# A change to a kernel

A Trainium2 kernel in raw Bass. Each change is traced through the code before it is run; then its result is given, and at the end why.

## The inputs

From the reference program:

~~~python
D_MODEL = 1024
BATCH = 1
SEQ = 512
DEPTH = 2
CTX_LEN = 256
GRID_W = 64
HEAD_DIM = 64
NA_HEADS = 6
NA_KR = 8
NA_KW = 16
NA_QB = 16
NA_SPAN = NA_QB + NA_KW
SWA_HEADS = 6
SWA_KV_HEADS = 2
SWA_WINDOW = 128
SWA_BLOCK = 128
FNET_GROUPS = 4
FNET_GROUP_DIM = 64
NA_WIDTH = NA_HEADS * HEAD_DIM
SWA_WIDTH = SWA_HEADS * HEAD_DIM
SWA_KV_WIDTH = SWA_KV_HEADS * HEAD_DIM
FNET_WIDTH = FNET_GROUPS * FNET_GROUP_DIM
D_MIX = NA_WIDTH + SWA_WIDTH + FNET_WIDTH
D_IN = 3 * NA_WIDTH + SWA_WIDTH + 2 * SWA_KV_WIDTH + FNET_WIDTH
IN_SPLITS = (NA_WIDTH, 2 * NA_WIDTH, 3 * NA_WIDTH, 3 * NA_WIDTH + SWA_WIDTH,
             3 * NA_WIDTH + SWA_WIDTH + SWA_KV_WIDTH, 3 * NA_WIDTH + SWA_WIDTH + 2 * SWA_KV_WIDTH)
D_FF = 256 * ((8 * D_MODEL // 3 + 255) // 256)
N_SUB = 3
N_MOD = 3 * N_SUB
MACARON_WEIGHT = 0.5
ROPE_BASE = 10000.0
RMS_EPS = 1e-6
NEG_INF = -1e30
CHUNK = 64
N_META = 16
EPS = 1e-6
N_EVEN = (DEPTH + 1) // 2
N_ODD = DEPTH // 2
CONV_W = 4
LRU_WIDTH = D_MODEL
def setup_inputs(seed=0):
    out = dict(first_inputs(seed))
    for name, value in second_inputs(seed + 1).items():
        if name != "x":
            out[name + "_2"] = value
    return out
def setup_inputs(seed=0):
    import zlib
    import numpy as np
    out = dict(_drawn_inputs(seed))
    spreads = {}
    factors = {'g_pre': 7.904,
     'g_post': 8.0,
     'na_rpb': 8.0,
     'swa_sink': 8.0,
     'lru_b_a_2': 25.487,
     'lru_b_x_2': 12.716,
     'ssd_d_2': 17.777,
     'odd_norm_2': 2.676,
     'ssd_conv_b_2': 3.334,
     'ssd_norm_2': 3.876}
    for name, (base, spread) in spreads.items():
        noise = np.random.default_rng([zlib.crc32(name.encode()), seed]).standard_normal(out[name].shape)
        drawn = base * np.exp(spread * noise) if base else spread * noise
        out[name] = __import__('jax').numpy.asarray(drawn.astype(out[name].dtype))
    for name, factor in factors.items():
        out[name] = (out[name] * factor).astype(out[name].dtype)
    return out
~~~

## The kernel

This version passes the check below. Parts that the changes do not touch are left out, as marked.

~~~python
from contextlib import ExitStack, contextmanager
import numpy as np
import concourse.bass as bass
from concourse import mybir
F32 = mybir.dt.float32
F32R = mybir.dt.float32r
ALU = mybir.AluOpType
ACT = mybir.ActivationFunctionType
AX_X = mybir.AxisListType.X
P = 128
D = 1024
DT = D // P
SEQ = 512
# ... lines 14 to 18 left out
DEPTH = 2
# ... lines 20 to 22 left out
S_PARTS = [(0, 2), (2, 4), (6, 4), (10, 4), (14, 4), (18, 4)]
S_UNITS = 4 + 4 * len(S_PARTS)
RUN = 4
RUNS = len(S_PARTS) - 1
PRODUCTS = 7 * RUN
N_MOD = 9
HD = 64
# ... lines 30 to 36 left out
NA_KEYS = [(0, 1), (0, 1, 2), (1, 2, 3), (2, 3)]
NA_TILES = [(0, 0), (0, 1), (1, 0), (1, 1), (1, 2), (3, 2), (3, 3)]
NA_BIAS = [0, 2, 2, 5]
SB_W = 1344
PRIME = 4
BF16 = mybir.dt.bfloat16
MOD_TILES = N_MOD * DT
MOD_FIRST = 2 * DT
MOD_DVE = 9
# ... lines 46 to 56 stand in the diff
        before = [[(m, p - 1)] if p else [] for m in (3, 4)]
        if p < RUN - 1:
            order += [(1, p)] + before[0] + [(7, p)] + before[1] + [(6, p), (2, p), (5, p)]
        else:
            order += [(1, p)] + before[0] + [(6, p)] + before[1] + [(5, p), (7, p), (3, p), (2, p), (4, p)]
    return order
ORDER = run_order()
AT = {mp: n for n, mp in enumerate(ORDER)}
PURE = {1: (0, 0), 2: (0, 1), 4: (1, 1)}
SUM_BANK = {3: 6, 6: 6, 5: 7, 7: 7}
def sum_step(m, p):
    return AT[m, p] - {5: 6, 6: 4, 7: 5 if p < RUN - 1 else 4, 3: 6}[m]
# ... lines 69 to 101 left out
def build(nc, xT, ctxT, metaT, const, masks, condb, condc, modw, wu, wg, rpb, rope, four, four_c, gatew, kept, out, stop=99):
    NU = wu.shape[0]
    BASE = 16512
    at = [BASE]
    def place(name, shape, dt, offset=None):
        size = 4 * int(np.prod(shape[1:]))
        if offset is None:
# ... lines 109 to 116 left out
    G4 = place("hidden_parts4", [P, 2, 4, T1], F32R, a_arena)
# ... lines 118 to 120 left out
    X12 = place("h_sums", [P, 2, 2, 4, T1 // 2], F32R, BASE)
    MOD0 = place("mod_first", [P, 4, D], F32, a_arena)
    MOD0B = place("mod_first_b", [P, 5, D], F32, a_arena + 49664)
    MODP = place("mod_first_k", [P, MOD_FIRST - MOD_DVE, DT, P], F32, BASE + DT * TOT * 4)
# ... lines 125 to 129 left out
    Y = place("y_tok", [P, T1 // P, D], F32)
    VB = place("normed", [P, DT, T1], F32, a_y)
# ... lines 132 to 141 left out
    TS = place("silu_gate", [P, 2, T1], F32, a_t + 6144)
    V = place("to_split", [P, 2, T1], F32, a_t)
# ... lines 144 to 150 left out
    MODW = place("mod_ring", [P, 2, D], F32, a_t + 12288)
    JUNK = place("mod_products", [P, D], BF16, a_t + 20480)
# ... lines 153 to 183 left out
    XS = place("ssd_x", [P, DT, T2], F32, a_arena + 16896)
    BC = place("ssd_bc", [P, 4, T2], F32, a_arena + 33792)
# ... lines 186 to 214 left out
    PS = nc.alloc_psum_tensor("psum", [P, 4, 1024], F32)
# ... lines 216 to 239 left out
    w_hi, w_split, unit_done = sem("w_hi"), sem("w_split"), sem("unit_done")
    silu_ready, psum_read = sem("silu_ready"), sem("psum_read")
    v_ready, v_hi, v_split = sem("v_ready"), sem("v_hi"), sem("v_split")
# ... lines 243 to 247 left out
    bank_done, bank_read = sem("y_bank_done"), sem("y_bank_read")
# ... lines 249 to 252 left out
    normed_ready, hsum_ready, hsum_hi, hsum_split = sem("normed_ready"), sem("h_sum_ready"), sem("h_sum_hi"), sem("h_sum_split")
# ... lines 254 to 298 left out
        for hi, (a, z) in enumerate(post):
# ... lines 300 to 312 left out
    for idx, sub in enumerate(subs):
# ... lines 314 to 366 left out
    def bank(b, w=SEQ, rows=P):
        return PSF[0:rows, b * SEQ:b * SEQ + w]
# ... lines 369 to 378 left out
    def normed(i, j):
        return VB[:, 4 * i:4 * i + 4, HT * j:HT * j + HT]
# ... lines 381 to 392 left out
    def sum_bank(m):
        return bank(SUM_BANK[m]).rearrange("p (k c) -> p k c", k=4)
# ... lines 395 to 402 left out
    def att_steps(sub):
        both = sub["T"] == T1
        steps = []
        for ot in range(6):
            na = ot < 3
            for t in range(6 if both else 4):
                st = dict(ot=ot, t=t, na=na, q=(ot if na else 6 + ot - 3), k=(3 + ot if na else 9),
                          vcol=[2 * ot * HD, 2 * ot * HD + HD] if na else [384, 384 + HD],
                          sink=None if na else ot - 3, first=t in (0, 4), last=t in (3, 5), end=t == (5 if both else 3),
# ... lines 412 to 416 left out
                st.update(tr=2 + (len(st["tt"]) == 5), tr0=sum(x["tr"] for x in steps))
# ... lines 418 to 423 left out
    with nc.Block() as block:
        @block.sync
        def _(sp):
            def mod_first(t):
                dst = mod0(t) if t < MOD_DVE else MODP[:, t - MOD_DVE].rearrange("p k m -> p (k m)")
                sp.dma_start(dst, modw[t]).then_inc(mod0_in[t], 16)
# ... lines 430 to 433 left out
            def pair_load(r):
                if r >= 3:
                    P_, unit = (r - 3) // 2, (r - 3) % 2
                    g, p = P_ // RUN, P_ % RUN
                    sp.wait_ge(wsum_ready, 4 * RUN * g + max(SUM_N[m, p] for m in ((7, 6, 3) if unit == 0 else (7, 5))))
                    sp.wait_ge(block_low_pure, 3 * RUN * g + max(LOW_PURE_N[m, p] for m in ((1, 2) if unit == 0 else (4,))))
# ... lines 440 to 451 left out
            def fast_loads(u, sub):
                fo, b = sub["fo"], sub["in"]
                first, out0, per_pair, per_out = MOD_PLAN[fo]
                tiles = iter(range(mod_first_of(fo), mod_first_of(fo + 1)))
                def mods(n):
                    for _, t in zip(range(n), tiles):
                        mod_load(t)
# ... lines 459 to 464 left out
                mods(first + 1)
                w_load(u + 2)
                w_load(u + 3)
                r = 2 * RUN * RUNS * fo
                end_r = r + 2 * RUN * RUNS
                w_load(u + 4)
                sp.wait_ge(unit_done, b["u"] + 3)
# ... lines 472 to 475 left out
                mods(out0)
                u += 6
                for g in range(RUNS):
                    for p in range(RUN):
# ... lines 480 to 482 left out
                                r += 1
                            if p == 0:
                                w_load(u + x)
                        mods(per_pair)
                    w_load(u + 2)
                    if g == RUNS - 1:
                        sp.wait_ge(product_done, PRODUCTS * RUNS * (fo + 1))
                        x_load(fo, 0, 2)
                    w_load(u + 3)
# ... lines 492 to 498 stand in the diff
            def x_load(fo, k0, k1):
                for k in range(k0, k1):
                    if fo:
                        sp.dma_start(XT[:, k], kept[:, k * TOT:(k + 1) * TOT]).then_inc(x_back, 16)
                    else:
                        sp.dma_start(XT[:, k, META:META + SEQ], xT[:, k]).then_inc(x_back, 16)
                        sp.dma_start(XT[:, k, META + SEQ:TOT], ctxT[:, k]).then_inc(x_back, 16)
                        sp.dma_start(XT[:, k, 0:META], metaT[:, k]).then_inc(x_back, 16)
            sp.dma_start(CBC[:].rearrange("p a n -> p (a n)"), condb).then_inc(cond_in, 16)
# ... lines 508 to 521 left out
            for idx, sub in enumerate(subs):
                if sub["fo"] is not None:
# ... lines 524 to 530 left out
        def _(pool):
            def low_part(u, s, i=0):
                pool.wait_ge(w_hi, u + 1)
                pool.tensor_tensor(SPL[:, s % 2, 1], RAW[:, s % 2], SPL[:, s % 2, 0].bitcast(F32),
                                   ALU.subtract).then_inc(w_split, 1)
# ... lines 536 to 543 left out
            for sub in subs:
                if sub["fo"] is None:
# ... lines 546 to 548 left out
                for x in range(2):
                    pool.wait_ge(w_hi, start + x + 3)
                    pool.tensor_tensor(W2[x][:, 1], RAW[:, x], W2[x][:, 0].bitcast(F32), ALU.subtract).then_inc(w_split, 1)
                low_parts(start + 4, 4)
                u = start + 8
                for g in range(RUNS):
# ... lines 555 to 558 left out
        def _(act):
            step = Chain(act, act_step)
            def high_part(u0, i, j):
                u = u0 + j
                if u >= n_units:
                    return
                act.wait_ge(raw_in[u % 2], (i * 2 + (u // 2 + 1)) * 16)
                if u >= 2:
                    act.wait_ge(unit_done, i * 4 + (u - 1))
                act.activation(SPL[:, u % 2, 0], RAW[:, u % 2], ACT.Copy).then_inc(w_hi, 1)
            def split_high(dst, src, e):
                act.wait_ge(v_ready, e + 1)
                act.activation(dst, src, ACT.Copy).then_inc(v_hi, 1)
            def squares(src, T, sq, wait=None):
                for m in range(DT):
# ... lines 574 to 576 left out
                    act.activation(SQ[:, m % 2, 0:T], src(m), ACT.Square).then_inc(sq_ready, 1)
            def root(pair, T, ready, count):
                n = T // P
                act.wait_ge(ready, count)
                ins = act.activation(ST[:, 1, 0:n], PS[:, pair % 4, 0:n], ACT.Sqrt, scale=1.0 / D, bias=col("eps"))
                if T % P:
                    ins = act.activation(ST[0:T % P, 1, n:n + 1], PS[0:T % P, pair % 4, n:n + 1], ACT.Sqrt, scale=1.0 / D,
                                         bias=col("eps", 0, 1, T % P))
                ins.then_inc(root_ready, 1)
            def entry_root(sub, hi):
                a, z = sub["halves"][hi]
# ... lines 588 to 590 left out
            def entry_squares(sub, before=None):
                for hi, (a, z) in enumerate(sub["halves"]):
                    for m in range(DT):
                        if before is not None:
                            act.wait_ge(resid_ready, before["xr"] + 8 * hi + m + 1)
                        act.activation(SQE[:, m, a:z], XT[:, m, META + a:META + z], ACT.Square).then_inc(esq_ready, 1)
                        if hi == 0 and m == DT - 1 and before is not None or hi == 1 and m == 2 and before is None:
                            entry_root(sub, 0)
            def pre_apply(sub, e0):
                l, s = sub["l"], sub["s"]
                for hi, (a, z) in enumerate(sub["halves"]):
                    for k in range(DT):
                        act.wait_ge(v_ready, e0 + 8 * hi + k + 1)
                        src = V[:, k % 2, a:z] if sub["fo"] is None else VB[:, k, a:z]
                        act.activation(H[:, 0, k, a:z], src, ACT.Identity, bias=mod_col(l, 3 * s, k, int(a >= SEQ))).then_inc(v_hi, 1)
                        if hi == 0 and k == 1:
                            entry_root(sub, 1)
            def ffn(sub, b):
                T = sub["T"]
                u, e, silu = b["u"], b["e"] + 16, b["silu"]
                for part, (f0, nf) in enumerate(F_PARTS):
                    with act.Fori(0, nf // 2) as i:
                        for j in range(4):
                            act.wait_ge(unit_done, i * 4 + (u + j + 1))
                            high_part(u, i, j + 2)
                            if j < 2:
                                act.wait_ge(v_ready, i * 2 + (e + j - 1))
                                act.activation(TS[:, j, 0:T], PS[:, (u + j) % 4, 0:T], ACT.Silu).then_inc(silu_ready, 1)
                            else:
                                split_high(G[:, 0, bass.ds(i * 2 + (j - 2), 1), 0:T].rearrange("p a t -> p (a t)"),
                                           V[:, j - 2, 0:T], i * 2 + (e + j - 2))
                    u += 2 * nf
                    e += nf
                    silu += nf
                    if part < len(F_PARTS) - 1:
                        out_units(u)
                    else:
                        last_out_units(sub, u)
                    u += 8
            def fast_ffn(sub, b):
                T, l, s, fo = sub["T"], sub["l"], sub["s"], sub["fo"]
                u, e = b["u"], b["e"] + 16
                if fo == 2:
                    act.wait_ge(product_done, PRODUCTS * RUNS * fo)
                    act.wait_ge(wsum_ready, 4 * RUN * RUNS * fo)
                    act.wait_ge(block_low_pure, 3 * RUN * RUNS * fo)
# ... lines 637 to 677 stand in the diff
                    if n < 4:
                        act.wait_ge(unit_done, u + 3 + n // 2)
                    else:
                        act.wait_ge(product_done, base + n - 3)
                    if m in PURE:
                        act.wait_ge(*raw_wait(g, p, PURE[m][0]))
                        src = raw_half(g, p, *PURE[m])
                    else:
                        act.wait_ge(wsum_ready, 4 * RUN * g + SUM_N[m, p])
                        src = sum_bank(m)
                    act.activation(w_block(n, 0), src, ACT.Copy).then_inc(block_hi, 1)
                def kept(n, dst, p, signal, free):
                    act.wait_ge(product_done, base + n + 1)
                    if free > 0:
                        act.wait_ge(signal, free)
                    act.activation(dst[:], bank(c_bank(p, "Q"), HT), ACT.Copy).then_inc(kept_ready, 1)
# ... lines 694 to 699 stand in the diff
                    if 1 <= q <= PRODUCTS:
                        m, p = ORDER[q - 1]
                        P_ = pair_of(g, p)
                        if m == 1:
                            kept(q - 1, KEPT_A, p, silu11_ready, P_)
                        if m == 6:
                            kept(q - 1, KEPT_B[p % 2], p, pair_v, 2 * P_ - 2)
                        if m == 5:
                            kept(q - 1, KEPT_D, p, pair_v, 2 * P_ - 1)
                        if m == 3:
                            act.wait_ge(product_done, base + q)
                            act.activation(TS[:, 0, HT:T1], bank(c_bank(p, "Q"), HT), ACT.Silu).then_inc(silu12_ready, 1)
                    for p in range(RUN):
                        P_ = pair_of(g, p)
                        if q == AT[2, p] + 2:
# ... lines 715 to 717 left out
                            act.activation(TS[:, 0, 0:HT], KEPT_A[:], ACT.Silu).then_inc(silu11_ready, 1)
                        if q == AT[4, p] + 3:
                            act.wait_ge(pair_v, 2 * P_ + 2)
                            act.activation(G4[:, 0, p], V[:, 0], ACT.Copy).then_inc(pair_hi, 1)
            def out_units(u):
                with act.Fori(0, 2) as i:
                    for j in range(4):
                        act.wait_ge(unit_done, i * 4 + (u + j + 1))
                        high_part(u, i, j + 2)
            def last_out_units(sub, u, J=4):
                T, b = sub["T"], sub["in"]
                ys, yb = b["ys"], sub["yb"]
                def y_square(t, a, z, part):
# ... lines 731 to 733 left out
                    act.activation(SQ[:, ys % 2, 0:z - a], Y[:, t, a:z], ACT.Square, accum_out=ST[:, part, t:t + 1]).then_inc(ysq_ready, 1)
                    ys += 1
                act.preload_act_table_set("sqrt_and_others")
                for j in range(2 * J - 1):
                    act.wait_ge(unit_done, u + j + 1)
                    high_part(u, 0, j + 2)
                    if j in ((4, 5) if J == 4 else (1,)):
                        for t in range((j - 4) * (T // 256), (j - 3) * (T // 256)) if J == 4 else range(T // P):
                            act.wait_ge(bank_read, yb + t + 1)
                            y_square(t, 0, SEQ, 0)
                for hi, (a, z) in enumerate(sub["post"]):
                    for t in range(a // P, z // P):
                        act.wait_ge(bank_read, yb + T // P + t + 1)
# ... lines 747 to 750 left out
                act.wait_ge(unit_done, u + 2 * J)
                high_part(u, 0, 2 * J + 1)
            def mix(sub, b):
# ... lines 754 to 761 left out
                for j in range(16):
                    act.wait_ge(unit_done, u + j + 1)
                    high_part(u, 0, j + 2)
                for r in range(4):
                    act.wait_ge(four_a_s, 4 * mx + r + 1)
                    act.activation(FA[:, r, 0:T], PS[:, r, 0:T], ACT.Copy).then_inc(four_ev, 1)
                for r in range(2):
                    split_high(H[:, 0, 6 + r, 0:T], V[:, r, 0:T], e + r)
# ... lines 770 to 779 left out
                for i in range(-1, N + 2):
                    if i + 1 < N:
# ... lines 782 to 786 left out
                        act.activation(SB[:, a % 3, :, 1 + w:1 + w + CTX], row2(PSF[:, 2 * SEQ:4 * SEQ])[:, :, 0:CTX], ACT.Copy,
                                       scale=QSCALE).then_inc(s_ctx, 1)
                    if 0 <= i < N:
                        st, a = steps[i], a0 + i
                        w = st["w"] + CTX
                        lo = 0 if st["sink"] is not None else 1
# ... lines 793 to 800 left out
                    if 0 <= i - 1 < N:
# ... lines 802 to 805 left out
                        for x in range(2):
                            act.wait_ge(s_tr, tr0 + st["tr0"] + x + 1)
                            act.activation(PT[:, x, 0:min(w, SEQ)], bank(4 + x, min(w, SEQ)), ACT.Copy).then_inc(s_trc, 1)
                        if st["tr"] == 3:
                            act.wait_ge(s_tr, tr0 + st["tr0"] + 3)
                            act.activation(PT[:, :, SEQ:SEQ + P], row2(bank(6, 2 * P)), ACT.Copy).then_inc(s_trc, 1)
# ... lines 812 to 816 left out
            def unit_steps(u, n):
                for j in range(n):
                    act.wait_ge(unit_done, u + j + 1)
                    high_part(u, 0, j + 2)
                    yield j
            def even_layer():
# ... lines 823 to 832 left out
                for j in unit_steps(u, 8):
                    if j >= 2:
                        act.wait_ge(conv_done, j - 1)
                    act.activation(pad_row(j), two(u + j), ACT.Copy).then_inc(pad_ready, 1)
                u += 8
                act.wait_ge(conv_done, 8)
                for g in range(4):
                    for t in range(2):
# ... lines 841 to 844 left out
                        for x, (dst, bias) in enumerate(((GR, "lru_ba"), (GI, "lru_bx"))):
                            act.activation(row2(dst[:, t]), twop(2 * (m % 2) + x), ACT.Sigmoid, bias=col(bias, m)).then_inc(gate_read, 1)
# ... lines 847 to 857 left out
                for j in unit_steps(u, 8):
                    act.wait_ge(v_ready, e + j - 1)
                    act.activation(row2(TG[:, j % 2]), two(u + j), ACT.Silu).then_inc(silu_ready, 1)
# ... lines 861 to 874 left out
                for j in unit_steps(u, 12):
                    act.wait_ge(conv_done, 8 + j - 1)
                    act.activation(pad_row(j), two(u + j), ACT.Copy).then_inc(pad_ready, 1)
# ... lines 878 to 881 left out
                for j in unit_steps(u, 8):
                    act.activation(row2(Z[:, j]), two(u + j), ACT.Silu).then_inc(silu_ready, 1)
                u += 8
                act.activation(IDS[:, 0], col("ident", 0, P), ACT.Copy)
                act.activation(IDS[:, 1], col("ssd_mask", 0, P), ACT.Copy).then_inc(ssd_const, 1)
# ... lines 887 to 893 left out
                for i, (a, z) in enumerate(SSD_TILES):
# ... lines 895 to 898 left out
                    act.activation(BTOK[0:R, i], t[:, 2:4], ACT.Copy).then_inc(cb_read, 1)
# ... lines 900 to 928 left out
            def xbc_silu(j):
                act.wait_ge(conv_done, 8 + j + 1)
                dst = XS[:, j] if j < 8 else BC[:, j - 8]
                act.activation(dst, CV[:, j % 2], ACT.Silu).then_inc(xbc_ready, 1)
            def odd_layer():
# ... lines 934 to 940 left out
                for j in unit_steps(u + 24, 8):
                    act.activation(SG[:, j], PS[:, (u + 24 + j) % 4, 0:SEQ], ACT.Silu).then_inc(silu_ready, 1)
                act.preload_act_table_set("natural_log_exp_and_others")
                act.activation(IDM[:, 0], col("ident", 0, P), ACT.Copy).then_inc(sb_const, 1)
                act.activation(IDM[:, 1], col("sb_mask", 0, P), ACT.Copy).then_inc(sb_const, 1)
# ... lines 946 to 991 left out
            act.activation(PRM[:, 13:14], col("ones"), ACT.Copy).then_inc(pad_ready, PRIME)
            for i, s in enumerate((silu_ready, v_hi, sq_ready)):
                act.activation(PRM[:, i:i + 1], col("ones"), ACT.Copy).then_inc(s, PRIME)
# ... lines 995 to 1022 left out
        def _(dve):
# ... lines 1024 to 1027 left out
            def low_split(dst, src, hi, e):
                dve.wait_ge(v_hi, e + 1)
                dve.wait_ge(v_ready, e + 1)
                dve.tensor_tensor(dst, src, hi.bitcast(F32), ALU.subtract).then_inc(v_split, 1)
# ... lines 1032 to 1044 left out
            def pre(sub, b):
                l, s, e = sub["l"], sub["s"], b["e"]
                tiles = [(hi, a, z, k) for hi, (a, z) in enumerate(sub["halves"]) for k in range(DT)]
                def low(i):
                    hi, a, z, k = tiles[i]
                    dve.wait_ge(v_hi, e + i + 1)
                    dve.wait_ge(v_ready, e + i + 1)
                    dve.scalar_tensor_tensor(H[:, 1, k, a:z], normed_tile(sub, k, a, z), mod_col(l, 3 * s, k, int(a >= SEQ)),
                                             H[:, 0, k, a:z].bitcast(F32), ALU.add, ALU.subtract).then_inc(v_split, 1)
                for i, (hi, a, z, k) in enumerate(tiles):
# ... lines 1055 to 1058 left out
                    dve.scalar_tensor_tensor(normed_tile(sub, k, a, z), XT[:, k, META + a:META + z],
                                             mod_col(l, 3 * s + 1, k, int(a >= SEQ)),
                                             PS[:, 2, SEQ * hi:SEQ * hi + z - a], ALU.mult, ALU.mult).then_inc(v_ready, 1)
# ... lines 1062 to 1078 left out
            def post(sub, b, after):
                l, s = sub["l"], sub["s"]
                if sub["fo"] is not None:
                    dve.wait_ge(x_back, 16 * DT * (3 + sub["fo"]))
                for g, (hi, a, z, ms, bk) in enumerate(sub["groups"]):
                    dve.wait_ge(yt_ready, b["yt"] + g + 1)
                    for x, m in enumerate(ms):
# ... lines 1086 to 1092 left out
                        if after is not None and hi == 0 and m in (3, 5, 7):
                            entry_pair(after, m // 2 - 1)
                        if after is not None and hi == 0 and m == 7:
                            entry_pair(after, 3)
                        if after is not None and hi == 1 and m == 5:
                            entry_recip(after, 0)
            def y_add(T, t, i, u, bd, first, J=4):
                y = Y[:, t, SEQ * i:SEQ * i + SEQ] if isinstance(i, int) else Y[:, t, bass.ds(i * SEQ, SEQ)]
                if t < T // P - 1:
                    dve.wait_ge(bank_done, i * (T // P - 1) + (bd + t + 1))
                else:
                    dve.wait_ge(unit_done, i * J + (u + J))
                if first:
                    return dve.tensor_copy(y, bank(t))
                return dve.tensor_tensor(y, y, bank(t), ALU.add)
            def out_units(u, T, first, yb, bd):
                dve.wait_ge(bank_read, yb)
                with dve.Fori(0, 2) as i:
                    for t in range(T // P):
                        y_add(T, t, i, u, bd, first).then_inc(bank_read, 1)
            def last_out_units(sub, u, first, J=4):
                T = sub["T"]
                dve.wait_ge(bank_read, sub["yb"])
                for t in range(T // P):
                    y_add(T, t, 0, u, sub["bd"], first, J).then_inc(bank_read, 1)
            def last_half(sub, u, first, J=4):
                T = sub["T"]
                for t in range(T // P):
                    y_add(T, t, 1, u, sub["bd"], first, J).then_inc(bank_read, 1)
# ... lines 1122 to 1124 left out
            def mod_half(t, c):
# ... lines 1126 to 1129 left out
                dst = JUNK[:] if c == 0 else MODW[:, d % 2]
                return dve.scalar_tensor_tensor(dst, MODW[:, d % 2], 1.0, CBC[:, c], ALU.mult, ALU.mult, accum_out=MODS[:, t, c:c + 1])
            def mod_tiles(tiles, n):
                for _, t in zip(range(n), tiles):
                    mod_half(t, 0)
                    mod_half(t, 1).then_inc(mod_used, 1)
# ... lines 1136 to 1148 left out
            def ffn(sub, b):
                T = sub["T"]
                u, e, silu = b["u"], b["e"] + 16, b["silu"]
                yb, bd = b["yb"], b["bd"]
                for part, (f0, nf) in enumerate(F_PARTS):
                    with dve.Fori(0, nf // 2) as i:
                        for j in range(2):
                            dve.wait_ge(unit_done, i * 4 + (u + j + 3))
                            dve.wait_ge(silu_ready, i * 2 + (silu + j + 1))
                            dve.wait_ge(v_hi, i * 2 + (e + j - 1))
                            dve.wait_ge(v_split, i * 2 + (e + j - 1))
                            dve.tensor_tensor(V[:, j, 0:T], TS[:, j, 0:T], PS[:, (u + j + 2) % 4, 0:T],
                                              ALU.mult).then_inc(v_ready, 1)
                            g = [G[:, x, bass.ds(i * 2 + j, 1), 0:T].rearrange("p a t -> p (a t)") for x in range(2)]
                            low_split(g[1], V[:, j, 0:T], g[0], i * 2 + (e + j))
                    u += 2 * nf
                    e += nf
                    silu += nf
                    if part < len(F_PARTS) - 1:
                        out_units(u, T, part == 0, yb, bd)
                    else:
                        last_out_units(sub, u, False)
                        u_last = u
                    yb += 2 * (T // P)
                    bd += 2 * (T // P - 1)
                    u += 8
                last_half(sub, u_last, False)
            def fast_ffn(sub, b):
                T, fo = sub["T"], sub["fo"]
                u, e, silu, yb, bd = b["u"], b["e"] + 16, b["silu"], b["yb"], b["bd"]
# ... lines 1179 to 1201 stand in the diff
                def head(g):
                    for m, p in SUM_ORDER:
                        if sum_step(m, p) < -2:
                            w_sum(g, m, p)
                dve.wait_ge(hsum_split, 4 * fo + 4)
                dve.wait_ge(v_split, e + 2)
# ... lines 1208 to 1225 stand in the diff
                last_out_units(sub, u, False, 2)
                dve.wait_ge(mod_used, mod_first_of(fo + 1))
                for done in MOD_FINISH[fo]:
                    finish_mods(*done)
                last_half(sub, u, False, 2)
            def w_sum(g, m, p):
                x = sum_bank(m)
                before = [mp for mp in SUM_ORDER[:SUM_N[m, p] - 1] if SUM_BANK[mp[0]] == SUM_BANK[m]]
                if before or g:
                    dve.wait_ge(block_low_sum, 4 * RUN * g + (LOW_SUM_N[before[-1]] if before else 0))
                if m == 7:
                    dve.wait_ge(*raw_wait(g, p, 0))
                    dve.wait_ge(*raw_wait(g, p, 1))
                    ins = dve.tensor_tensor(x, raw_half(g, p, 0, 0), raw_half(g, p, 1, 0), ALU.subtract)
# ... lines 1240 to 1242 left out
                if m == 6:
                    dve.wait_ge(*raw_wait(g, p, 0))
                    dve.wait_ge(wsum_ready, 4 * RUN * g + SUM_N[5, p])
                    ins = dve.tensor_tensor(x, sum_bank(5), raw_half(g, p, 0, 0), ALU.subtract)
                if m == 3:
                    dve.wait_ge(wsum_ready, 4 * RUN * g + SUM_N[6, p])
                    ins = dve.tensor_tensor(x, raw_half(g, p, 0, 1), x, ALU.subtract)
                ins.then_inc(wsum_ready, 1)
            def w_step(g, q):
                if q + 3 < PRODUCTS:
# ... lines 1253 to 1255 left out
                    src = raw_half(g, p, *PURE[m]) if m in PURE else sum_bank(m)
                    dve.tensor_tensor(w_block(n, 1), src, w_block(n, 0).bitcast(F32), ALU.subtract)\
# ... lines 1258 to 1261 left out
            def head_steps(g):
                for q in (-3, -2):
                    w_step(g, q)
            def fast_run(g, tiles, per_pair):
                base = PRODUCTS * g
                held = {}
                for q in range(-1, PRODUCTS + 5):
                    for p in range(RUN):
                        P_ = pair_of(g, p)
                        a, b_, d = KEPT_A[:], KEPT_B[p % 2][:], KEPT_D[:]
                        c22_step = max(AT[5, p], AT[7, p]) + 2
                        if q == c22_step:
                            dve.wait_ge(kept_ready, 3 * P_ + 3)
                            dve.wait_ge(product_done, base + AT[7, p] + 1)
                            dve.tensor_tensor(d, d, bank(c_bank(p, "R"), HT), ALU.add).then_inc(c22_ready, 1)
                        if q == AT[2, p] + 1:
                            dve.wait_ge(kept_ready, 3 * P_ + 1)
                            dve.wait_ge(product_done, base + AT[2, p] + 1)
                            dve.tensor_tensor(a, a, bank(c_bank(p, "P"), HT), ALU.add).then_inc(c11_ready, 1)
                        if q == AT[4, p] + 1:
                            dve.wait_ge(kept_ready, 3 * P_ + 2)
                            dve.wait_ge(product_done, base + AT[4, p] + 1)
                            dve.tensor_tensor(b_, b_, bank(c_bank(p, "R"), HT), ALU.add).then_inc(c21_ready, 1)
                    w_step(g, q)
                    for p in range(RUN):
                        P_ = pair_of(g, p)
                        c22_step = max(AT[5, p], AT[7, p]) + 2
                        if q == max(AT[3, p] + 2, c22_step + 1):
                            dve.wait_ge(silu12_ready, P_ + 1)
                            dve.wait_ge(c22_ready, P_ + 1)
                            if P_ > 0:
                                dve.wait_ge(pair_hi, P_)
                                dve.wait_ge(pair_split, P_)
                            dve.tensor_tensor(V[:, 0, HT:T1], TS[:, 0, HT:T1], KEPT_D[:], ALU.mult).then_inc(pair_v, 1)
                        if q == AT[4, p] + 2:
                            dve.wait_ge(silu11_ready, P_ + 1)
                            dve.wait_ge(c21_ready, P_ + 1)
                            dve.tensor_tensor(V[:, 0, 0:HT], TS[:, 0, 0:HT], KEPT_B[p % 2][:], ALU.mult).then_inc(pair_v, 1)
                        if q == AT[4, p] + 4:
                            dve.wait_ge(pair_hi, P_ + 1)
                            dve.wait_ge(pair_v, 2 * P_ + 2)
                            dve.tensor_tensor(G4[:, 1, p], V[:, 0], G4[:, 0, p].bitcast(F32), ALU.subtract).then_inc(pair_split, 1)
                        if per_pair and q == AT[1, p] + 2:
                            held[p] = next(tiles)
                            mod_half(held[p], 0)
                        if per_pair and q == AT[1, p] + 4:
                            mod_half(held[p], 1).then_inc(mod_used, 1)
            def mix(sub, b):
                T, l = sub["T"], sub["l"]
                u, e, a0, mx = b["u"], b["e"] + 16, b["att"], b["mix"]
                for j in range(10):
                    dve.wait_ge(unit_done, u + j + 1)
# ... lines 1314 to 1322 left out
                def value_features(j):
                    dve.wait_ge(unit_done, u + j + 1)
# ... lines 1325 to 1354 left out
                for r in range(2):
                    dve.wait_ge(four_b_s, 2 * mx + r + 1)
                    v_free(e + r)
                    dve.tensor_copy(V[:, r, 0:T], PS[:, r, 0:T]).then_inc(v_ready, 1)
# ... lines 1359 to 1363 left out
                for i in range(-1, N + 3):
# ... lines 1365 to 1401 left out
                    if 0 <= i - 2 < N and steps[i - 2]["last"]:
# ... lines 1403 to 1415 left out
                        if st["end"]:
                            dve.memset(PRM[:, 14:15], 0.0).then_inc(v_ready, 1)
# ... lines 1418 to 1423 left out
            def pre_plain(q, un, T, gain, e):
                rstd(q)
                dve.wait_ge(rb_ready, q + 1)
                for k in range(DT + 1):
                    if k < DT:
                        v_free(e + k)
                        dve.scalar_tensor_tensor(V2[:, k % 2], XT[:, k, 0:T2], col(gain, k), PS[:, (un + 3) % 4, 0:T2],
                                                 ALU.mult, ALU.mult).then_inc(v_ready, 1)
# ... lines 1432 to 1455 left out
            def even_layer():
# ... lines 1457 to 1484 left out
                for j in range(9):
                    if j < 8:
                        dve.wait_ge(silu_ready, SI2 + j + 1)
                        v_free(e + j)
                        dve.tensor_tensor(V2[:, j % 2], TG[:, j % 2], LX[:, j], ALU.mult).then_inc(v_ready, 1)
# ... lines 1490 to 1493 left out
                for j in range(8):
                    dve.wait_ge(unit_done, u + j + 1)
                    dve.tensor_tensor(row2(XT[:, j, 0:T2]), row2(XT[:, j, 0:T2]), two(u + j), ALU.add).then_inc(psum_read, 1)
                u += 8
                dve.wait_ge(unit_done, u + 1)
# ... lines 1499 to 1545 left out
                for c in range(11):
# ... lines 1547 to 1566 left out
                    if c < 8:
                        dve.wait_ge(s_mm_, c + 1)
                        if i == 0:
                            dve.tensor_copy(STATE[:, g], bank(7)).then_inc(state_ready, 1)
                        else:
                            step(dve.tensor_tensor(heads3(STATE[:, g]), heads3(STATE[:, g]),
                                                   TOTB[:, i, 8 * g:8 * g + 8].unsqueeze(2).broadcast_to([P, 8, HD]), ALU.mult))
                            dve.tensor_tensor(STATE[:, g], STATE[:, g], bank(7), ALU.add).then_inc(state_ready, 1)
# ... lines 1575 to 1591 left out
                for k in range(DT + 1):
                    if k < DT:
                        v_free(e + k)
                        dve.scalar_tensor_tensor(V2[:, k % 2], XS[:, k], col("ssd_norm", k), PS[:, (u + 2 + k // 4) % 4, 0:T2],
                                                 ALU.mult, ALU.mult).then_inc(v_ready, 1)
# ... lines 1597 to 1599 left out
            def residual(u, sqn, T, xr):
                for j in range(8):
                    dve.wait_ge(unit_done, u + j + 1)
# ... lines 1603 to 1613 left out
            def odd_layer():
# ... lines 1615 to 1619 left out
                dve.wait_ge(unit_done, u + 1)
                dve.tensor_copy(row2(KK[:, 0]), two(u)).then_inc(psum_read, 1)
                def value_features(j):
                    dve.wait_ge(unit_done, u + j + 1)
# ... lines 1624 to 1636 left out
                for j in range(9, 16):
                    dve.wait_ge(unit_done, u + j + 1)
                    dve.tensor_copy(row2(KK[:, j - 8]), two(u + j)).then_inc(psum_read, 1)
                for j in range(16, 24):
                    dve.wait_ge(unit_done, u + j + 1)
# ... lines 1642 to 1692 left out
            def sb_out(m, e):
                dve.wait_ge(sb_pv, m + 1)
                dve.wait_ge(silu_ready, SI2 + 24)
                v_free(e + m)
                dve.tensor_tensor(V3[:, m % 2], PS[:, 3, (m % 2) * SEQ:(m % 2) * SEQ + SEQ], SG[:, m], ALU.mult).then_inc(v_ready, 1)
# ... lines 1698 to 1704 left out
            dve.memset(PRM[:, 15:16], 0.0).then_inc(bank_read, 6)
# ... lines 1706 to 1736 left out
        def _(pe):
# ... lines 1738 to 1809 left out
            def first_pair(sub, waits):
# ... lines 1811 to 1820 left out
                halves = [(a, z) for a, z in sub["halves"] if a < T]
                for hi, (a, z) in enumerate(halves):
                    done = hi == len(halves) - 1
                    for k in range(DT):
                        pe.wait_ge(v_split, e + 8 * hi + k + 1)
                        ins = column(0, k, a, z)
                        if done and k == DT - 1:
                            ins.then_inc(unit_done, 1)
# ... lines 1829 to 1837 left out
                ins.then_inc(unit_done, 1)
            def unit(u, i, j, src, T, KT, wait, ready=None, cap=DT, t0=0, w=None):
                pair = (u + j) % 4
# ... lines 1841 to 1851 left out
                ins.then_inc(unit_done, 1)
            def out_unit(u, i, j, src, T, KT, yb, ready, cap, entry, J=4, split=v_split):
# ... lines 1854 to 1856 left out
                for t in range(n):
# ... lines 1858 to 1861 left out
                    if j % J == 0:
                        pe.wait_ge(bank_read, half * n + (yb + t + 1 - n))
# ... lines 1864 to 1902 left out
            def ffn(sub, b):
                T = sub["T"]
                u, e, silu, pr, yb = b["u"], b["e"] + 16, b["silu"], b["pr"], b["yb"]
# ... lines 1906 to 1928 left out
            def fast_ffn(sub, b):
                T, fo = sub["T"], sub["fo"]
                u, e, silu, pr, yb = b["u"], b["e"] + 16, b["silu"], b["pr"], b["yb"]
# ... lines 1932 to 1954 left out
            def fast_run(g, fo, yb):
                for n, (m, p) in enumerate(ORDER):
                    P_ = pair_of(g, p)
                    if m in PURE:
                        pe.wait_ge(block_low_pure, 3 * RUN * g + LOW_PURE_N[m, p])
                    else:
                        pe.wait_ge(block_low_sum, 4 * RUN * g + LOW_SUM_N[m, p])
                    name = {1: "Q", 6: "Q", 5: "Q", 3: "Q", 7: "R", 4: "R", 2: "P"}[m]
                    to = c_bank(p, name)
                    if m in (1, 7, 2) and p < 2:
                        pe.wait_ge(bank_read, yb - T1 // P + to + 1)
                    elif m == 1:
                        pe.wait_ge(silu12_ready, P_ - 1)
                    elif m == 7:
                        pe.wait_ge(c21_ready, P_ - 1)
                    elif m == 2:
                        pe.wait_ge(c11_ready, P_ - 1)
                    elif m == 4:
                        pe.wait_ge(c22_ready, P_ + 1)
                    else:
                        pe.wait_ge(kept_ready, 3 * P_ + {6: 1, 5: 2, 3: 3}[m])
                    if m in (4, 5, 6, 7):
                        pe.wait_ge(hsum_split, 4 * fo + {5: 1, 6: 2, 7: 3, 4: 4}[m])
                    for k in range(4):
                        for n_, (wp, xp) in enumerate(((0, 0), (0, 1), (1, 0))):
                            ins = pe.matmul(bank(to, HT), w_block(n, wp)[:, k], moving(m, xp)[:, k], start=m in (1, 7, 2) and k == 0 and n_ == 0,
                                            stop=k == 3 and n_ == 2, skip_group_check=True)
                    ins.then_inc(product_done, 1)
# ... lines 1983 to 2411 left out
def unit_stream(i):
# ... lines 2413 to 2425 left out
    for l in range(DEPTH):
        ffn(l, 0)
        w = i["w_in"][l]
        pair = np.concatenate([np.arange(h * HD, h * HD + HD) for h in (0, 3, 1, 4, 2, 5)])
# ... lines 2430 to 2455 left out
def mod_tiles(w):
    tiles = np.ascontiguousarray(w.transpose(0, 2, 1)).reshape(DEPTH * MOD_TILES, P, D)
    for t in range(MOD_DVE, MOD_FIRST):
        tiles[t] = w[0][:, t * P:(t + 1) * P].reshape(DT, P, P).transpose(1, 0, 2).reshape(P, D)
    return tiles
# ... lines 2461 to 2485 left out
~~~

## The check

Each version is built for the chip and then run in the instruction-level simulator with its race detector on. The run must end, and the outputs must be finite and agree with the reference within bounds. A version can fail by a data race, a semaphore race, a deadlock, NaN or inf, wrong values, a read of memory that it has not written, or a refusal by the build. The simulator fills memory that was never written with NaN and refuses most reads of bytes that still belong to an earlier tile.

## Change 1, to the kernel above

~~~diff
--- before.py
+++ after.py
@@ -46,11 +46,11 @@
 def out_ks(KT, j, J=4):
     n = [KT // J + (x < KT % J) for x in range(J)]
     return range(sum(n[:j]), sum(n[:j + 1]))
-MOD_PLAN = [(2, 2, 1, 6), (2, 2, 1, 4), (2, 2, 1, 4)]
+MOD_PLAN = [(2, 4, 1, (5, 5, 6, 6)), (2, 2, 1, (4, 4, 4, 4)), (2, 2, 1, (4, 4, 4, 4))]
 MOD_FINISH = [[(0, 16, 64)], [(0, 64, 72), (1, 0, 32)], [(1, 32, 72)]]
 def mod_plan_count(fo):
     first, out0, pair, out = MOD_PLAN[fo]
-    return first + out0 + RUNS * RUN * pair + (RUNS - 1) * out
+    return first + out0 + RUNS * RUN * pair + sum(out)
 def run_order():
     order = []
     for p in range(RUN):
@@ -492,7 +492,7 @@
                     if g == RUNS - 1:
                         x_load(fo, 2, DT)
                     else:
-                        mods(per_out)
+                        mods(per_out[g])
                     u += 4
                 w_load(u)
                 w_load(u + 1)
@@ -637,41 +637,58 @@
                 for j in range(2):
                     act.wait_ge(raw_in[j], 16 * ((u + 2) // 2 + 1))
                     act.activation(W2[j][:, 0], RAW[:, j], ACT.Copy).then_inc(w_hi, 1)
-                for hi, (a, z) in enumerate(sub["halves"]):
-                    for k in range(DT):
+                def shift(k):
+                    for hi, (a, z) in enumerate(sub["halves"]):
                         act.wait_ge(v_split, b["e"] + 8 * hi + k + 1)
                         act.activation(VB[:, k, a:z], VB[:, k, a:z], ACT.Identity, bias=mod_col(l, 3 * s, k, int(a >= SEQ)))\
                            .then_inc(normed_ready, 1)
                 def hsum_high(dst, src, n):
                     act.wait_ge(hsum_ready, 4 * fo + n)
                     act.activation(dst, src, ACT.Copy).then_inc(hsum_hi, 1)
+                for k in range(4):
+                    shift(k)
                 for j in range(2):
                     act.wait_ge(unit_done, u + j + 1)
                     act.wait_ge(raw_in[j], 16 * ((u + 4) // 2 + 1))
                     act.activation(SPL[:, j, 0], RAW[:, j], ACT.Copy).then_inc(w_hi, 1)
+                for k in range(4, DT):
+                    shift(k)
+                for j in range(2):
                     act.activation(TS[:, j, 0:T], PS[:, (u + j) % 4, 0:T], ACT.Silu).then_inc(silu_ready, 1)
                 if fo:
                     act.wait_ge(x_kept, 16 * fo)
                 hsum_high(X12[:, 0, 0], normed(0, 0), 1)
-                hsum_high(X12[:, 1, 0], normed(1, 1), 3)
                 for j in range(2):
                     act.wait_ge(unit_done, u + j + 3)
                     split_high(G4[:, 0, j], V[:, j, 0:T], e + j)
+                    if j == 0:
+                        hsum_high(X12[:, 1, 0], normed(1, 1), 3)
                 hsum_high(X3[:, 0], normed(0, 1), 2)
                 hsum_high(quarter(0, 1, 0), normed(1, 0), 4)
                 u += 4
-                for j in range(2):
-                    act.wait_ge(unit_done, u + j + 1)
-                    high_part(u, 0, j + 2)
+                act.wait_ge(unit_done, u + 1)
+                high_part(u, 0, 2)
+                y_copies(sub, 0, u)
+                act.wait_ge(unit_done, u + 2)
+                high_part(u, 0, 3)
                 for x in range(RUNS):
-                    fast_run(RUNS * fo + x, u)
+                    fast_run(RUNS * fo + x, u, sub if x == 0 else None)
                     u += 4
                     if x < RUNS - 1:
                         for j in range(2):
                             act.wait_ge(unit_done, u + j + 1)
                             high_part(u, 0, j + 2)
                 last_out_units(sub, u, 2)
-            def fast_run(g, u):
+            def y_copies(sub, i, u):
+                n, b = sub["T"] // P, sub["in"]
+                act.wait_ge(bank_read, b["yb"] + n * i)
+                for t in range(n):
+                    if t < n - 1:
+                        act.wait_ge(bank_done, b["bd"] + (n - 1) * i + t + 1)
+                    else:
+                        act.wait_ge(unit_done, u + 2 * i + 2)
+                    act.activation(Y[:, t, SEQ * i:SEQ * i + SEQ], bank(t), ACT.Copy).then_inc(bank_read, 1)
+            def fast_run(g, u, sub):
                 base = PRODUCTS * g
                 def block_high(n):
                     m, p = ORDER[n]
@@ -694,6 +711,8 @@
                 for q in range(-3, PRODUCTS + 4):
                     if q + 3 < PRODUCTS:
                         block_high(q + 3)
+                    if q == -1 and sub is not None:
+                        y_copies(sub, 1, u)
                     if q in (PRODUCTS - 2, PRODUCTS):
                         act.wait_ge(product_done, base + q)
                         high_part(u, 0, 4 + (q == PRODUCTS))
@@ -1179,23 +1198,27 @@
                 first, out0, per_pair, per_out = MOD_PLAN[fo]
                 tiles = iter(range(mod_first_of(fo), mod_first_of(fo + 1)))
                 mod_tiles(tiles, first)
+                def hsum_low(dst, src, hi, n):
+                    dve.wait_ge(hsum_hi, 4 * fo + n)
+                    dve.tensor_tensor(dst, src, hi.bitcast(F32), ALU.subtract).then_inc(hsum_split, 1)
+                def hidden(j):
+                    dve.wait_ge(unit_done, u + j + 3)
+                    dve.wait_ge(silu_ready, silu + j + 1)
+                    dve.tensor_tensor(V[:, j, 0:T], TS[:, j, 0:T], PS[:, (u + j + 2) % 4, 0:T], ALU.mult).then_inc(v_ready, 1)
+                dve.wait_ge(normed_ready, 16 * fo + 8)
+                dve.tensor_tensor(normed(0, 0), normed(0, 1), normed(0, 0), ALU.subtract).then_inc(hsum_ready, 1)
                 dve.wait_ge(normed_ready, 16 * (fo + 1))
-                dve.tensor_tensor(normed(0, 0), normed(0, 1), normed(0, 0), ALU.subtract).then_inc(hsum_ready, 1)
                 dve.tensor_tensor(normed(0, 1), normed(1, 1), normed(0, 1), ALU.subtract).then_inc(hsum_ready, 1)
                 dve.wait_ge(hsum_ready, 4 * fo + 1)
                 dve.tensor_tensor(normed(1, 1), normed(1, 1), normed(0, 0), ALU.subtract).then_inc(hsum_ready, 1)
+                hidden(0)
+                hsum_low(X12[:, 0, 1], normed(0, 0), X12[:, 0, 0], 1)
+                low_split(G4[:, 1, 0], V[:, 0, 0:T], G4[:, 0, 0], e)
+                hsum_low(X12[:, 1, 1], normed(1, 1), X12[:, 1, 0], 2)
+                hidden(1)
                 dve.wait_ge(hsum_ready, 4 * fo + 3)
                 dve.tensor_tensor(normed(1, 0), normed(1, 0), normed(1, 1), ALU.subtract).then_inc(hsum_ready, 1)
-                def hsum_low(dst, src, hi, n):
-                    dve.wait_ge(hsum_hi, 4 * fo + n)
-                    dve.tensor_tensor(dst, src, hi.bitcast(F32), ALU.subtract).then_inc(hsum_split, 1)
-                hsum_low(X12[:, 0, 1], normed(0, 0), X12[:, 0, 0], 1)
-                hsum_low(X12[:, 1, 1], normed(1, 1), X12[:, 1, 0], 2)
-                for j in range(2):
-                    dve.wait_ge(unit_done, u + j + 3)
-                    dve.wait_ge(silu_ready, silu + j + 1)
-                    dve.tensor_tensor(V[:, j, 0:T], TS[:, j, 0:T], PS[:, (u + j + 2) % 4, 0:T], ALU.mult).then_inc(v_ready, 1)
-                    low_split(G4[:, 1, j], V[:, j, 0:T], G4[:, 0, j], e + j)
+                low_split(G4[:, 1, 1], V[:, 1, 0:T], G4[:, 0, 1], e + 1)
                 hsum_low(X3[:, 1], normed(0, 1), X3[:, 0], 3)
                 hsum_low(quarter(0, 1, 1), normed(1, 0), quarter(0, 1, 0), 4)
                 u += 4
@@ -1208,18 +1231,22 @@
                 for part in range(RUNS + 1):
                     g = RUNS * fo + part
                     if part < RUNS:
-                        dve.wait_ge(bank_read, yb)
-                        for i in range(2):
-                            if i == 1:
-                                head(g)
-                                head_steps(g)
-                            for t in range(T // P):
-                                y_add(T, t, i, u, bd, part == 0, 2).then_inc(bank_read, 1)
-                            if i == 0:
-                                mod_tiles(tiles, per_out - 2 if part else out0)
+                        if part == 0:
+                            mod_tiles(tiles, out0)
+                            head(g)
+                            head_steps(g)
+                        else:
+                            dve.wait_ge(bank_read, yb)
+                            for i in range(2):
+                                if i == 1:
+                                    mod_tiles(tiles, per_out[part - 1] // 2)
+                                    head(g)
+                                    head_steps(g)
+                                for t in range(T // P):
+                                    y_add(T, t, i, u, bd, False, 2).then_inc(bank_read, 1)
                         fast_run(g, tiles, per_pair)
                         if part < RUNS - 1:
-                            mod_tiles(tiles, 2)
+                            mod_tiles(tiles, (per_out[part] + 1) // 2)
                         yb += 2 * (T // P)
                         bd += 2 * (T // P - 1)
                         u += 4
~~~

### Trace

1. Hunks in order.
- `MOD_PLAN` takes tuples, `out0` of the first ffn becomes 4, and `mod_plan_count` sums the tuple.
- SP issues `mods(per_out[g])`.
- ACT `fast_ffn`: shifts run per k over both halves, around two SPL copies and before both Silus. The copy of `normed(1, 1)` comes after `split_high` of j=0. `y_copies(sub, 0, u)` follows `high_part(u, 0, 2)`.
- ACT `y_copies`: reads banks 0..5, writes `Y`, increments `bank_read`. `fast_run` calls it for i=1 at q == -1.
- DVE: the first h sum starts at `normed_ready` 16·fo+8, and `hidden` and the low parts are interleaved with the sums.
- DVE part 0: no `y_add`, only `mod_tiles(out0)`, `head`, `head_steps`. Later parts split `per_out` in two.

2. Tile counts. For fo=0, 2+4+20+22 = 48, and the old plan gave 2+2+20+24 = 48. For fo=1 and 2, 2+2+20+16 = 40, unchanged. DVE takes `(per_out[part] + 1) // 2` after run `part` and `per_out[part - 1] // 2` in the next part: 5 = 3+2, 6 = 3+3, 4 = 2+2. The sums agree, so `dve.wait_ge(mod_used, mod_first_of(fo + 1))` is reachable.

3. Can the two-slot `MODW` ring deadlock? The wait inside `mod_load` is left out, but two slots require tile t-2 to be used before tile t is loaded. In relative numbers at fo=0, SP loads 0..2, then `mods(out0)` loads 3..6, and tile 6 needs tile 4. DVE consumes 0, 1 first, then 2..5 at part 0 before `head` asks for raw halves. Next comes one tile per pair, with SP one ahead. After run 0, SP loads 11..15, and 15 needs 13. DVE uses 10..12 after the run, then 13 and 14 after the i=0 adds. Those adds need out units whose weights, `w_load(u + x)` at p == 0, stand ahead of `mods` on SP. With 6 (run 2), SP's last tile needs one from the i == 1 group, again before `head`. No circle forms.

4. Shifts. `shift(0..3)` gives 8 increments over both halves. `normed(0, 0)` and `normed(0, 1)` are k 0..3 over all columns, so waiting for 16·fo+8 covers both operands. The sum using `normed(1, 1)` waits for 16·(fo+1). Each shift waits for `v_split` e+8·hi+k+1, so the DVE `low` read of that tile is over. The SPL copies between them wait on `unit_done` u+1 and u+2. `first_pair` needs `v_split`, not these sums, so there is no circle.

5. ACT against DVE on sums.
- DVE: sums 1, 2, 3; `hidden(0)`; low 1 (`hsum_hi` 1); G4 low 0 (`v_hi` e+1); low 2 (`hsum_hi` 2); `hidden(1)`; sum 4; G4 low 1; low 3; low 4.
- ACT: high of sum 1 (hi 1); G4 high 0 after `v_ready` e+1; high of sum 3 (hi 2); G4 high 1 after `v_ready` e+2; high of sum 2 (hi 3); high of sum 4 (hi 4).
Every wait points to something earlier on the other queue. Sum 4 reads `normed(1, 1)` after the wait for `hsum_ready` 4·fo+3. Low 2 reads it through `hsum_hi` 2, which ACT gave after that same count. The Trainium skill's page on VectorE says program order alone does not make a same-engine read after write safe; these waits supply the order.

6. PSUM reuse. Out unit 0 may start on `v_split` e+1 and write banks 0..5. Banks 0..3 are read by the two Silus; both precede `split_high` of G4 0 on ACT, and the DVE low part waits for its `v_hi`. Banks 4, 5 are read by `hidden(0)`, ahead on DVE. `hidden(1)` reads pair 3, banks 6 and 7, which six output tiles do not touch. `head` later writes bank 7 on DVE behind `hidden(1)`; ACT's copies read only 0..5.

7. `Y` against `VB`. `VB` is placed at `a_y`, the address of `Y`: 6·1024·4 = 24576 bytes and 8·768·4 = 24576 bytes, a full overlap. DVE used to write Y after its own low parts; now ACT writes it. Can `act.activation(Y[...])` precede `hsum_low(X3[:, 1], normed(0, 1), ...)` or the `normed(1, 0)` one? `bank_done` and `unit_done` u+2 come from PE, whose out units need `v_split` e+2, and that increment stands before lows 3 and 4 on DVE. Those two waits do not close it.

8. Another path. ACT runs `high_part(u, 0, 2)` before the copies; with u advanced by 4 this is unit base+6, and it waits on `raw_in` for it. SP's load `w_load(u + x)`, x=0, after `u += 6`, stands behind `mods(out0)`. At fo=1, `mods(out0)` loads relative tiles 3 and 4, and tile 4 needs tile 2 used; at fo=0, tiles 4..6 need 2..4. DVE uses tile 2 in part 0's `mod_tiles(tiles, out0)`, after lows 3 and 4 and after `dve.wait_ge(hsum_split, 4 * fo + 4)`. The chain is low 4, `mod_used`, SP load, `raw_in`, ACT write. It holds for all three fast subs, given the ring wait of step 3.

9. Could that chain block? To reach `mod_tiles(out0)`, DVE needs only ACT instructions before `high_part(u, 0, 2)`. SP's waits ahead of `mods(out0)` include `unit_done` b.u+3. Lines 472 to 475 and 480 to 482 are left out and unchanged. No circle is visible.

10. `bank_read` now has two producers. ACT waits for yb before i=0 and yb+6 before i=1. DVE in part 1 waits for its advanced yb = old+12, so its increments follow all twelve of ACT's. That wait also orders the first `tensor_tensor` read of Y after ACT's writes. PE's half-1 wait and the `yb - T1 // P + to + 1` wait in `fast_run` see ordered increments.

11. i=1 copies. `block_high(0)` and `(1)` wait `unit_done` u+3. PE's third out unit needs `bank_read` of half 0, given before `fast_run`. `block_high(2)` waits u+4, then `y_copies(sub, 1, u)` uses bd+5+t+1 and u+4, both reached; `high_part(u, 0, 3)` has supplied the last weights. Product 0 waits for its bank's read. On DVE, `head` handles (7, 0) only, since `sum_step` is 1-5 = -4 while (6, 0) and (5, 0) give -2. ACT's `block_high(1)` depends on it, and DVE reaches it without needing ACT's copies. `head_steps` wants blocks 0 and 1, both before the i=1 copies.

12. Legality: ACT reads fp32 PSUM and writes fp32 SBUF, 512 columns, which the skill's PSUM page allows. No space grows.

13. Weighing: no fault was found. The riskiest access is ACT's write of Y over VB, ordered only through `mods(out0)` on SP and closed by `high_part(u, 0, 2)` before `y_copies`. The left-out `mod_load` wait carries the remaining doubt, as a race. The forecast is a pass.

Verdict before the run: it passes the check (chance of passing: 82 in 100).

### Result

The version failed with a data race.

~~~text
RaceCondition: Single-core race (core 0)
WRITE(y_tok_65) without proper synchronization with prior op READ(normed_66) which is DVE instruction #77, but this WRITE is only synchronized with DVE instructions through #76.
Prior Instruction I-7421 : DVE TensorTensor wait:S[h_sum_hi]>=3 out=[dt.float32r@h_sum3_53_set+1536:[[3072, 128], [1, 1536]]] in=[dt.float32@normed_66_set+384:[[6144, 128], [768, 4], [1, 384]], dt.float32@h_sum3_53_set:[[3072, 128], [1, 1536]]] op=AluOpType.subtract  update:S[h_sum_split]++1
Current Instruction I-1579 : ACT Activation wait:S[y_bank_done]>=1 out=[dt.float32@y_tok_65_set:[[6144, 128], [1, 512]]] in=[dt.float32@psum_set:[[4096, 128], [1, 512]], 0, 1, 0] func=ActivationFunctionType.Copy  update:S[y_bank_read]++1
~~~

## Trying a fix

The ACT write is the first instruction of `y_copies(sub, 0, u)`: it waits for `y_bank_done` 1 and writes `Y[:, 0, 0:512]`. DVE #77 waits for `h_sum_hi` 3, so it is `hsum_low(X3[:, 1], normed(0, 1), ...)` of fo=0, which reads `VB` at the same address. The DVE instruction just before it, the low part of G4 1, gives `v_split` e+2; that matches the limit #76. The change moved the Y write from DVE, behind all low parts, to ACT. The path through `mods(out0)` and `raw_in` claimed in steps 8 and 13 supplied no order here, likely because of a left-out line. ACT must wait for all four `hsum_split` increments of this ffn; that also covers the `normed(1, 0)` read. Only half 0 needs it, since half 1 follows on ACT.

~~~diff
--- before.py
+++ after.py
@@ -669,4 +669,5 @@
                 act.wait_ge(unit_done, u + 1)
                 high_part(u, 0, 2)
+                act.wait_ge(hsum_split, 4 * fo + 4)
                 y_copies(sub, 0, u)
                 act.wait_ge(unit_done, u + 2)
~~~

Count 4·fo+4 comes with low 4, after lows 1 to 3, so every DVE read of VB ends before ACT writes Y. DVE reaches low 4 with `hsum_hi` 1 to 4 and `v_hi` e+2, all issued by ACT before the new wait, so no circle arises. No count or space changes. The remaining risk is a second race that this one hid, around the earlier `head` or the half-1 copies. A pass is the likelier outcome. Chance of passing: 77 in 100.

The patched version passed the check.

The pass confirms that the detector had missed an order from the last low parts to the half-0 copies. The message names low part 3, low part 4 comes after it, and low parts 1 and 2 stand before the limit #76; count 4·fo+4 covers all four. The patched version was not run on a chip. The patch gives the write a direct wait on its reader and keeps the change. That the path through `mods(out0)` "supplied no order here" is what the message shows. The left-out line blamed was a guess, marked likely.

## Why change 1 failed

The deciding rule comes from the message: a writer must be synchronised with the completion of the last read of the bytes. Low part 3 with k=0 reads elements 384 to 767 and the first copy writes 0 to 511, so 384 to 511 are shared. Before the change, DVE's own `dve.wait_ge(hsum_split, 4 * fo + 4)` stood before its Y writes.

Whether a chip is harmed is unclear. The printed code does not settle that.

The trace in hindsight. Step 7 found the exact pair and correctly said that "Those two waits do not close it." Step 8 then closed it by "The chain is low 4, `mod_used`, SP load, `raw_in`, ACT write." The middle link was the assumed two-slot wait from step 3, inside `mod_load`, which is not printed. "It holds for all three fast subs, given the ring wait of step 3" therefore rested on a wait that nobody had read. The chain did not count because it is absent: SP's u is two units ahead of the sub's, so the load of base+6 is `w_load(u + 4)`, ahead of `mods(out0)`.

The printed code gave enough warning: the ACT replacement had no wait on `hsum_split`, the only semaphore that low 3 increments. Step 13 named this as the riskiest access but repeated the closure. The overlap size, tile counts and `sum_step` values in steps 2, 7 and 11 recount correctly.

To carry over. When writes to a buffer that overlaps another move to a different engine, check that the new writer is ordered after the old contents' last reader, by that reader's semaphore or by a chain of waits that can each be read in the code. Do not count a chain whose middle wait is unprinted as shown.
